# A change to a kernel

A Trainium2 kernel in raw Bass. Each change is traced through the code before it is run; then its result is given, and at the end why.

## The inputs

From the reference program:

~~~python
D_MODEL = 1024
BATCH = 1
SEQ = 256
DEPTH = 1
N_MEM = 256
EPS = 1e-6
NEG = -1e30
A_HEADS = 16
A_HEAD_DIM = 64
A_WIDTH = A_HEADS * A_HEAD_DIM
MOBA_BLOCK = 256
MOBA_TOPK = 3
MOBA_Q_CHUNK = 32
ROPE_THETA = 10000.0
B_HEADS = 8
B_KEY_DIM = 128
B_VAL_DIM = D_MODEL // B_HEADS
B_KEY_WIDTH = B_HEADS * B_KEY_DIM
B_VAL_WIDTH = B_HEADS * B_VAL_DIM
HGRN_CHUNK = 64
X_HEADS = 4
X_HEAD_DIM = D_MODEL // X_HEADS
FFN_HIDDEN = ((8 * D_MODEL + 3 * 256 - 1) // (3 * 256)) * 256
IN_WIDTHS = (A_WIDTH, A_WIDTH, A_WIDTH, B_KEY_WIDTH, B_KEY_WIDTH, B_VAL_WIDTH, B_VAL_WIDTH, D_MODEL, D_MODEL)
IN_WIDTH = A_WIDTH * 3 + B_KEY_WIDTH * 2 + B_VAL_WIDTH * 2 + D_MODEL * 2
DEPTH_2 = 2
CTX_LEN = 256
GRID_W = 64
N_MIXERS = 2
N_LAYERS_A = (DEPTH_2 + 1) // 2
N_LAYERS_B = DEPTH_2 // 2
BRANCH_WIDTH = D_MODEL
DA_HEAD_DIM = 64
DA_HEADS = BRANCH_WIDTH // (2 * DA_HEAD_DIM)
DA_QK_WIDTH = DA_HEADS * 2 * DA_HEAD_DIM
DA_IN_WIDTH = 2 * DA_QK_WIDTH + 2 * BRANCH_WIDTH
def setup_inputs(seed=0):
    out = dict(first_inputs(seed))
    for name, value in second_inputs(seed + 1).items():
        if name != "x":
            out[name + "_2"] = value
    return out
def setup_inputs(seed=0):
    import zlib
    import numpy as np
    out = dict(_drawn_inputs(seed))
    spreads = {}
    factors = {'norm_mix_g': 5.298,
     'hgrn_lb_logits': 2.695,
     'hgrn_norm_g': 7.691,
     'norm_x_g': 8.0,
     'norm_mem_g': 8.0,
     'norm_ffn_g': 3.948,
     'final_norm_g': 2.808,
     'ada_b_2': 2.678,
     'post_g_2': 2.721,
     'a_subln_g_2': 3.35,
     'b_qk_g_2': 8.0}
    for name, (base, spread) in spreads.items():
        noise = np.random.default_rng([zlib.crc32(name.encode()), seed]).standard_normal(out[name].shape)
        drawn = base * np.exp(spread * noise) if base else spread * noise
        out[name] = __import__('jax').numpy.asarray(drawn.astype(out[name].dtype))
    for name, factor in factors.items():
        out[name] = (out[name] * factor).astype(out[name].dtype)
    return out
~~~

## The kernel

This version passes the check below. Parts that the changes do not touch are left out, as marked.

~~~python
import math
from contextlib import ExitStack
import numpy as np
import concourse.bass as bass
from concourse import mybir
F32 = mybir.dt.float32
F32R = mybir.dt.float32r
I32 = mybir.dt.int32
U32 = mybir.dt.uint32
ALU = mybir.AluOpType
ACT = mybir.ActivationFunctionType
AX_X = mybir.AxisListType.X
P = 128
T = 256
D = 1024
DT = D // P
# ... lines 17 to 43 left out
RAW, HL, LOOK = 7, 4, 3
NLIN = 3
def program(nc, dram, out_dram):
    ctx = ExitStack()
    with ctx:
        base = 16512
        SLAB = DT * T * 4
# ... lines 51 to 61 left out
        at[0] += 14 * SLAB
        def slab(name, i, shape, dt=F32, extra=0):
            return place(name, [P] + shape, dt, slab0 + i * SLAB + extra)
        probs = place("probs", [P, 4, 512])
        probsT = place("probsT", [P, 2, 512])
        rot = place("rot", [P, 2, 512])
        rstd = place("rstd", [P, 2, 512])
        sqr = place("sqr", [P, 2, 512])
        ms = place("ms", [P, 40, 4])
        rt = ms
        mhalf = place("mhalf", [P, 1])
        ident = place("ident", [P, P])
        ones = place("ones", [P, P])
        causal = place("causal", [P, 2 * P])
        hmask_at = at[0]
        hmask = place("hmask", [P, LEVELS, P], U32)
        tab2 = place("tab2", [P, 4, T], F32, hmask_at)
        cs1 = place("cs1", [P, 2, T])
        cols = place("cols", [P, NCOLS])
        ada = place("ada", [P, 48, 2])
        stat = place("stat", [P, 4, 4, 2])
        lbt = place("lbt", [P, 4, 8])
        lamt = place("lamt", [P, 6])
        coef = place("coef", [P, 4, 8])
        assert at[0] <= 229368, at[0]
        xT = slab("xT", 0, [DT, T])
        XH, XL = slab("XH", 1, [DT, T], F32R), slab("XL", 2, [DT, T], F32R)
        Q, K = slab("Q", 3, [DT, T]), slab("K", 4, [DT, T])
        V = slab("V", 5, [2, D])
        qb, fb, og = slab("qb", 6, [DT, T]), slab("fb", 7, [DT, T]), slab("og", 9, [DT, T])
        ib = slab("ib", 8, [2, D])
        ga, gb = slab("ga", 10, [DT, T]), slab("gb", 11, [DT, T])
        AH, AL = slab("AH", 12, [DT, T], F32R), slab("AL", 13, [DT, T], F32R)
        memT = slab("memT", 0, [DT, T])
        MH, ML = slab("MH", 1, [DT, T], F32R), slab("ML", 2, [DT, T], F32R)
        kh = slab("kh", 3, [DT, T])
        decF, decB = slab("decF", 4, [4, T]), slab("decB", 4, [4, T], F32, SLAB // 2)
        qk = [slab("qk0", 5, [2, 4, T]), slab("qk1", 12, [2, 4, T])]
        KX, VX = slab("KX", 13, [DT, T]), slab("VX", 0, [2, D])
# ... lines 101 to 108 stand in the diff
        WH, WL = slab("WH", 12, [2, DT, T], F32R), slab("WL", 3, [2, DT, T], F32R)
        silu_c = slab("silu_c", 2, [DT, 32])
        adaT = slab("adaT", 0, [512])
        wideT = [slab("wideT0", 2, [4, 512]), slab("wideT1", 5, [4, 512])]
        Q2, K2 = slab("Q2", 10, [DT, 2 * T]), slab("K2", 8, [DT, 2 * T])
        V2 = slab("V2", 6, [4, D])
        ZH, ZL = slab("ZH", 8, [DT, 2 * T], F32R), slab("ZL", 6, [DT, 2 * T], F32R)
        Y2 = slab("Y2", 12, [DT, 2 * T])
        QB = slab("QB", 8, [DT, T])
        KB = slab("KB", 9, [GQ_KV, 2 * T])
        VB = slab("VB", 9, [4, GQ_KV * GQ_HD], F32, SLAB // 2)
        BH, BL = slab("BH", 6, [DT, T], F32R), slab("BL", 7, [DT, T], F32R)
        YB, ZB = slab("YB", 12, [DT, T]), slab("ZB", 13, [DT, T])
        W3H, W3L = slab("W3H", 10, [2, DT, T], F32R), slab("W3L", 3, [2, DT, T], F32R)
        sqr2 = slab("sqr2", 5, [4, T])
        def psum(name):
            return ctx.enter_context(nc.psum_tensor(name, [P, 512], F32))
        lin = [psum(f"lin{i}") for i in range(NLIN)]
        sc_bank = [psum("score0"), psum("score1")]
        pt_bank, o_bank, sum_bank = psum("pt_bank"), psum("o_bank"), psum("sum_bank")
        ada_bank = [sc_bank[0], sc_bank[1], pt_bank]
        hg_banks = [(sc_bank[0], sc_bank[1]), (pt_bank, o_bank)]
        def sem(name):
            return ctx.enter_context(nc.semaphore(name))
        w_landed = [sem(f"w_landed{i}") for i in range(RAW)]
        w_hi_ready, w_lo_ready = sem("w_hi_ready"), sem("w_lo_ready")
        w_used = sem("w_used")
        c_in, c_ready = sem("c_in"), sem("c_ready")
        ada_used, ada_out, ada_turned, ada_ready = (sem(n) for n in ("ada_used", "ada_out", "ada_turned", "ada_ready"))
        lin_out = [sem(f"lin_out{i}") for i in range(NLIN)]
        cols_in = sem("cols_in")
        pool_const = sem("pool_const")
        const_in, x_in, mem_in, x_again, ctx_in, tab_in = (sem(n) for n in
                                                            ("const_in", "x_in", "mem_in", "x_again", "ctx_in", "tab_in"))
        tables = sem("tables")
        tables_act = sem("tables_act")
        tables_pe = sem("tables_pe")
        sq_ready, sq_used = sem("sq_ready"), sem("sq_used")
        sq2_ready, sq2_used = sem("sq2_ready"), sem("sq2_used")
        ms_ready, rt_ready = sem("ms_ready"), sem("rt_ready")
        bc_ready, rstd_ready = sem("bc_ready"), sem("rstd_ready")
        op_hi, op_ready = sem("op_hi"), sem("op_ready")
        u_ready = sem("u_ready")
        res_ready = sem("res_ready")
        half_done = sem("half_done")
        gate_in, silu_done = sem("gate_in"), sem("silu_done")
        hg_dec, hg_k = sem("hg_dec"), sem("hg_k")
# ... lines 156 to 162 stand in the diff
        silu_2 = sem("silu_2")
        dve_chain, act_chain = sem("dve_chain"), sem("act_chain")
        stored = sem("stored")
        def col(name, i=0):
            return cols[:, COLS[name][0] + i:COLS[name][0] + i + 1]
        def colr(name):
            a, n = COLS[name]
            return cols[:, a:a + n]
        steps = []
# ... lines 172 to 178 stand in the diff
        pending = []
        defer = [False]
        def evac_pending():
            while pending:
                steps.append(("evac", pending.pop(0)))
        def lin_step(stage, t, kts, feat, op, width, evac, kind="split", part=None):
            pieces = []
            for tt in ([t] if feat else [t, t + 1]):
                k = 0
                while k < kts and part != 1:
                    n = min(DT, kts - k)
                    tile = {"stage": stage, "t": tt, "k": k, "n": n, "kind": kind, "i": len(tiles)}
                    tile["s"] = n_split[0]
                    n_split[0] += 1
                    tiles.append(tile)
                    pieces.append(tile)
                    k += n
            g = n_lin[0]
            n_lin[0] += 1
            stage_last[stage] = g
            slot = len(rot_uses)
            if evac[0] == "silu":
                rot_uses.append(("lin", g + 1))
                n_gate[0] += 1
            elif evac[0] == "zgate":
                n_z[0] += 1
                rot_uses.append(("z", n_z[0]))
            if part == 0:
                n_half[0] += 1
            pos = n_split[0]
            s = {"g": g, "pieces": pieces, "feat": feat, "op": op, "w": width, "evac": evac, "part": part,
                 "t": t, "stage": stage, "pos": pos, "kind": kind, "kts": kts, "half": n_half[0],
                 "slot": slot, "z": n_z[0], "gate": n_gate[0], "first_slot": None if feat or kind != "split" else (pos - 2) % HL}
            assert feat or (pos % 2 == 0)
            if evac[0] == "qk3":
# ... lines 214 to 219 stand in the diff
                pending.append(s)
        def together(stage, ts):
            members = [s for kind, s in steps if kind == "lin" and (s["stage"], s["t"]) in [(stage, t) for t in ts]]
            members = members[-len(ts):]
            for s in members:
                s["members"] = members
        def operand(H, L, wide=False, ops=None):
            return {"H": H, "L": L, "wide": wide, "ops": ops}
        def new_norm(n_in, W, bank=None):
            n = n_norm[0]
            n_norm[0] += 1
            return {"n": n, "inv": 1.0 / n_in, "w": W, "bank": bank or sum_bank, "own": bank is not None}
        def new_sq(N, k, src, tts, K):
            count = n_sq2 if N["own"] else n_sq
            m = count[0]
            count[0] += 1
            N["m"] = count[0]
            return {"N": N, "k": k, "src": src, "tts": tts, "K": K, "m": m}
        def own_sq(N, k, src, after):
            s = new_sq(N, k, src, N["w"] // P, DT)
            s["after"] = after
            steps.append(("sqa", s))
            own_late.append(s)
            assert len(own_late) <= 4
        def own_sums():
            while own_late:
                steps.append(("sqmm", own_late.pop(0)))
        def sq_step(N, k, src, K=DT, after=None, kind="sq"):
            s = new_sq(N, k, src, N["w"] // P, K)
            s["after"] = after
            s["pos"] = n_split[0]
            if kind == "sq":
                steps.append(("sq", s))
                return
            if k:
                steps.append(("sqmm", N["late"]))
            N["late"] = s
            steps.append(("sqa", s))
# ... lines 258 to 269 left out
        def gain_step(k, src, gain, H, L, after=None):
            n_op[0] += 1
            n_hi[0] += 1
            steps.append(("gain", {"k": k, "src": src, "gain": gain, "H": H, "L": L, "after": after, "op": n_op[0],
                                   "hi": n_hi[0], "pos": n_split[0]}))
        def shift_step(N, layer, st, src, H, L, pos=None):
            first = n_op[0]
            n_op[0] += DT
            n_hi[0] += DT
            for k in range(0, DT, 2):
                steps.append(("shift", {"N": N, "layer": layer, "st": st, "src": src, "H": H, "L": L, "op0": first,
# ... lines 281 to 295 left out
        def rope_step(dst, halves, cos, sin, after_g=None, after_res=None):
            steps.append(("rope", {"r": n_rope[0], "dst": dst, "half": halves, "cos": cos, "sin": sin,
                                   "after_g": after_g, "after_res": after_res, "slot": len(rot_uses)}))
# ... lines 299 to 301 left out
        def ada_some(k):
            for _ in range(k):
# ... lines 304 to 308 left out
                for half in range(2):
                    n = 2 * DT * g + 2 * kt + half
                    tile = {"stage": "ada", "t": n, "k": 0, "n": DT, "kind": "ada", "i": len(tiles), "a": n}
# ... lines 312 to 318 left out
        def attention(new_units, fill, fill_first=False):
            todo = []
            for cb in new_units:
                cb["c"] = len(combos)
                combos.append(cb)
                for u in cb["units"]:
                    u["u"] = len(units)
                    u["c"] = cb["c"]
                    u["bank"] = sc_bank[u["u"] % 2]
# ... lines 328 to 368 left out
        def feat8(stage, op, evac, width=T, kts=DT, fill=None):
            for t in range(8):
                lin_step(stage, t, kts, True, op, width, evac)
# ... lines 372 to 396 left out
        def head_a(h):
# ... lines 398 to 404 left out
            return {"units": [u], "blocks": [(0, 0), (128, 128), (256, 256)], "out": (r, 64),
                    "copies": [(slice(0, 384), probsT, slice(0, 384))],
                    "pv": [(0, 256, vh[0], (0, 256), True, False), (128, 128, vh[1], (256, 128), False, True)],
                    "first": h % 2 == 0, "last": h % 2 == 1,
# ... lines 409 to 412 left out
        def fill_w():
            for _ in range(3):
                if todo:
                    n, t, ev, feat = todo.pop(0)
                    lin_step(n, t, DT, feat, XW, T, ev)
# ... lines 418 to 449 left out
        for i in range(2 * ROUNDS):
# ... lines 451 to 454 left out
            if kv:
                n, t, ev, feat = kv.pop(0)
                lin_step(n, t, DT, feat, MW, T, ev)
# ... lines 458 to 480 left out
        def residual(stage, op, kts, gain, H, L, beside=None, ada_each=0):
            N = new_norm(D, T)
            ops = []
            for t in range(8):
                ada_some(ada_each)
                lin_step(stage, t, kts, True, op, T, ("add", hres))
                if t == 0 and beside:
                    beside()
                sq_step(N, t, hres[:, t, :], DT, ("g", lin_of[stage, t]), "late")
                if gain:
                    gain_step(t, hres[:, t, :], gain, H[:, t, :], L[:, t, :], ("g", n_lin[0] - 1))
                    ops.append(n_op[0])
            return N, operand(H, L, ops=ops) if gain else None
        def first_two(N, first, second):
            defer[0] = True
            first()
# ... lines 497 to 501 left out
        N3, op3 = residual("w_out", operand(GH, GL), DT, "norm_x", NH, NL)
# ... lines 503 to 509 left out
        def head_x(h):
# ... lines 511 to 518 left out
            return {"units": [u], "blocks": [(0, 0), (128, 256), (256, 128), (384, 384)], "out": (0, 128), "pv": pv,
                    "copies": [(slice(0, 512), probsT, slice(0, 512))], "first": True, "last": True,
# ... lines 521 to 527 left out
        N4, op4 = residual("wo_x", operand(CH, CL), DT, "norm_ffn", NH, NL)
        steps.append(("silu_c", {}))
        NP = [new_norm(D, T), new_norm(D, T)]
        for t in range(FT):
# ... lines 532 to 537 left out
            def gate():
                lin_step("gate", t, DT, True, op4, T, ("silu", None, N4))
            def up():
                lin_step("up", t, DT, True, op4, T, ("up", None, N4))
            if t == 0:
                first_two(N4, gate, up)
            else:
                gate()
                up()
# ... lines 547 to 571 left out
        def wide_2(stage, t, dst):
            lin_step(stage, t, DT, True, W2, 2 * T, ("act", dst))
# ... lines 574 to 586 left out
        def head_da(h):
            made = []
            vh = [V2[:, i, h * 128:h * 128 + 128] for i in range(4)]
            for part in range(3):
# ... lines 591 to 613 left out
                made.append({"units": us, "blocks": blocks, "out": (0, 128), "pv": pv, "copies": copies, "head": h,
                             "first": True, "last": True, "evac": ("copy", Q2[:, h, :], 512), "need_v": h // 2 * 2})
# ... lines 616 to 664 left out
        def gate_half(st, t):
            half = slice(st * T, (st + 1) * T)
            n_z[0] += 1
            rot_uses.append(("z", n_z[0]))
            steps.append(("zgate", {"t": t, "z": n_z[0], "slot": len(rot_uses) - 1, "g": lin_of["z_2", t], "w": T,
                                    "silu": n_z[0], "raw": K2[:, :, half], "O": Q2[:, :, half], "H": ZH[:, :, half],
                                    "L": ZL[:, :, half]}))
# ... lines 672 to 719 left out
        for t, N in enumerate(q_norms):
            N["bank"], N["col"] = pt_bank, 4 * t
# ... lines 722 to 756 left out
        def head_gq(h):
            kv_ = h // (GQ_HEADS // GQ_KV)
            made = []
            for part in range(2):
# ... lines 761 to 767 left out
                made.append({"units": [u], "blocks": [(kt * 128, kt * 128) for kt in range(4)], "out": (0, 128),
                             "pv": pv, "copies": [(slice(0, 512), wideT[h % 2][:, :, part * 128:part * 128 + 128], None)],
                             "head": h, "first": True, "last": True, "evac": ("copy", QB[:, h, :], T)})
# ... lines 771 to 773 left out
        def gate_3(t):
            n_z[0] += 1
            rot_uses.append(("z", n_z[0]))
            steps.append(("zgate", {"t": t, "z": n_z[0], "slot": len(rot_uses) - 1, "g": lin_of["z_3", t], "w": T,
                                    "silu": n_z[0], "raw": ZB, "O": QB, "H": BH, "L": BL, "heads": heads_gq + t + 1}))
# ... lines 779 to 822 left out
        w_out_pos = max(s["pos"] for k, s in steps if k == "lin" and s["stage"] == "w_out")
        def after_lin(eng, g):
            for b in range(NLIN):
                uses = len(range(b, g + 1, NLIN))
                if uses:
                    eng.wait_ge(lin_out[b], uses)
        def lin_done(eng, s):
            if s["part"] == 0:
                eng.wait_ge(half_done, s["half"])
            else:
                eng.wait_ge(w_used, s["pos"])
        def source_ready(eng, after, first):
# ... lines 835 to 842 left out
            elif after[0] == "g":
                after_lin(eng, after[1])
# ... lines 845 to 859 left out
        def rot_free(eng, slot):
            if slot >= 2:
                kind, n = rot_uses[slot - 2]
# ... lines 863 to 870 left out
        def _(sp):
            sp.dma_start(cols[:, :], dram["cols"]).then_inc(cols_in, 16)
            sp.dma_start(xT[:, :, :], dram["xT"]).then_inc(x_in, 16)
            for name, dst in (("positions", rot[:, 0, 0:T].bitcast(I32)), ("ident", ident[:, :]),
                              ("ones", ones[:, :]), ("causal", causal[:, :]), ("hmask", hmask[:, :, :])):
                sp.dma_start(dst, dram[name]).then_inc(const_in, 16)
            def load(tile):
# ... lines 878 to 886 left out
                sp.dma_start(raw[:, i % RAW, 0:n], dram[tile["stage"]][tile["t"], :, tile["k"] * P:tile["k"] * P + n])\
# ... lines 888 to 895 left out
        def _(pe):
# ... lines 897 to 911 left out
            def begin(s):
                begun.append(s["g"])
                products(s, range(DT // 2))
            def products(s, ks):
                g = s["g"]
                bank = lin[g % NLIN]
                if g >= NLIN:
                    pe.wait_ge(lin_out[g % NLIN], g // NLIN)
                if s["stage"] in ("br_attn", "wo_x"):
                    pe.wait_ge(heads_out, s["groups"])
                if s["stage"] == "w_out":
                    after_lin(pe, stage_last["br_hgrn"])
                if s["stage"] == "ffn_out":
                    after_lin(pe, stage_last["up"])
                op, W = s["op"], s["w"]
                H, L, wide = op["H"], op["L"], op["wide"]
                new = op["ops"] is not None and op not in seen_op
                if new:
                    seen_op.append(op)
                two_streams = len(H.shape) == 4
                def moving(X, k):
                    return (X[:, :, k, :] if wide else X[:, 0, k, :]) if two_streams else X[:, k, :]
                def tokens(X, k, tt):
                    if two_streams:
                        return X[:, tt // 2, k, tt % 2 * P:(tt % 2 + 1) * P]
                    return X[:, k, tt * P:(tt + 1) * P]
                for tile in s["pieces"]:
                    pe.wait_ge(w_hi_ready, tile["s"] + 1)
                    pe.wait_ge(w_lo_ready, tile["s"] + 1)
                    slot = tile["s"] % HL
                    if not s["feat"]:
                        continue
                    for k in range(tile["n"]) if ks is None else ks:
                        wh = w_hi[:, slot, k * P:(k + 1) * P]
                        wl = w_lo[:, slot, k * P:(k + 1) * P]
                        kk = tile["k"] + k
                        first, final = kk == 0, kk == s["kts"] - 1
                        if new:
# ... lines 950 to 957 stand in the diff
                if s["feat"]:
                    return
                slot = s["first_slot"]
                tts = range(2) if s["part"] is None else range(2 * s["part"], 2 * s["part"] + 2)
                for tt in tts:
                    o = bank[:, tt % 2 * 2 * P:(tt % 2 + 1) * 2 * P]
                    for k in range(DT):
                        wh = w_hi[:, slot:slot + 2, k * P:(k + 1) * P]
                        wl = w_lo[:, slot:slot + 2, k * P:(k + 1) * P]
                        xh, xl = tokens(H, k, tt), tokens(L, k, tt)
                        nc.tensor.matmul(o, xh, wh, start=(k == 0), stop=False)
                        nc.tensor.matmul(o, xh, wl, start=False, stop=False)
                        last = nc.tensor.matmul(o, xl, wh, start=False, stop=(k == DT - 1))
                if s["part"] == 0:
                    last.then_inc(half_done, 1)
                else:
                    last.then_inc(w_used, 2)
            def side_by_side(members):
                first = members[0]
                op, W = first["op"], first["w"]
                H, L, wide = op["H"], op["L"], op["wide"]
                if op["ops"] is not None:
                    seen_op.append(op)
                for s in members:
                    if s["g"] >= NLIN:
                        pe.wait_ge(lin_out[s["g"] % NLIN], s["g"] // NLIN)
                    pe.wait_ge(w_hi_ready, s["pieces"][0]["s"] + 1)
                    pe.wait_ge(w_lo_ready, s["pieces"][0]["s"] + 1)
                def moving(X, k):
                    if len(X.shape) == 4:
                        return X[:, :, k, :] if wide else X[:, 0, k, :]
                    return X[:, k, :]
                for k in range(DT):
                    if op["ops"] is not None:
                        pe.wait_ge(op_ready, op["ops"][k])
                    if "gates" in first:
                        pe.wait_ge(gate_used, first["gates"] + k + 1)
                    for s in members:
                        slot = s["pieces"][0]["s"] % HL
                        bank = lin[s["g"] % NLIN]
                        wh = w_hi[:, slot, k * P:(k + 1) * P]
                        wl = w_lo[:, slot, k * P:(k + 1) * P]
                        nc.tensor.matmul(bank[:, 0:W], wh, moving(H, k), start=k == 0, stop=False)
                        nc.tensor.matmul(bank[:, 0:W], wh, moving(L, k), start=False, stop=False)
                        last = nc.tensor.matmul(bank[:, 0:W], wl, moving(H, k), start=False, stop=k == DT - 1)
# ... lines 1003 to 1024 left out
            def sq(s):
                own, bank = s["N"]["own"], s["N"]["bank"]
# ... lines 1027 to 1038 left out
                for tt in range(s["tts"]):
                    src = sqr2[:, s["m"] % 4, tt * P:(tt + 1) * P] if own else sqr[:, s["m"] % 2, tt * P:(tt + 1) * P]
                    last = nc.tensor.matmul(bank[:, c0 + 2 * tt:c0 + 2 * tt + 2], src, ones[:, 0:2], start=(s["k"] == 0 and tt == 0),
                                            stop=(s["k"] == s["K"] - 1 and tt == s["tts"] - 1))
                last.then_inc(sq2_used if own else sq_used, 1)
            def bc(s):
# ... lines 1045 to 1050 left out
                for tt in range(s["tts"]):
                    last = nc.tensor.matmul(s["N"]["bank"][:, tt * P:(tt + 1) * P],
# ... lines 1053 to 1055 left out
            def score(u):
# ... lines 1057 to 1069 left out
                if "need_q" in u:
                    after_lin(pe, lin_of["q_x", u["need_q"]])
                elif "need_g" in u:
                    after_lin(pe, u["need_g"])
                for c0, w, q_, k_, st, sp_ in u["mm"]:
                    last = nc.tensor.matmul(u["bank"][:, c0:c0 + w], q_, k_, start=st, stop=sp_)
# ... lines 1076 to 1085 left out
            def values(cb):
                pe.wait_ge(pt_ready, cb["c"] + 1)
                if "need_v" in cb:
                    after_lin(pe, lin_of["v_2", cb["need_v"]])
                if cb["first"] and cb["g0"]:
                    pe.wait_ge(heads_out, cb["g0"])
                r0, m = cb["out"]
                for c0, w, v_, b, st, sp_ in cb["pv"]:
                    moving = probsT[:, cb["c"] % 2, b[0]:b[0] + b[1]] if isinstance(b, tuple) else b
                    last = nc.tensor.matmul(o_bank[r0:r0 + m, c0:c0 + w], v_, moving, start=st, stop=sp_)
# ... lines 1096 to 1121 left out
            def hvalues(s):
                grp = s["grp"]
                after_lin(pe, stage_last["g_b"])
# ... lines 1125 to 1177 left out
        def _(act):
            chained = [0]
            split_done = [0]
            scal = nc.scalar
            def chain(ins):
                chained[0] += 1
                ins.then_inc(act_chain, 1)
                act.wait_ge(act_chain, chained[0])
            def split(upto, stream):
                for i in range(split_done[0], min(upto, len(splits))):
# ... lines 1188 to 1194 left out
                    scal.copy(w_hi[:, i % HL, 0:n], raw[:, tile["i"] % RAW, 0:n]).then_inc(w_hi_ready, 1)
                    split_done[0] = i + 1
            def setup(s):
                act.wait_ge(tables, 1)
                scal.activation(cs1[:, :, :], cs1[:, :, :], ACT.Sin).then_inc(tables_act, 1)
                act.wait_ge(tables_pe, 1)
                scal.activation(lamt[:, 2:4], sum_bank[:, 0:2], ACT.Exp).then_inc(tables_act, 1)
                act.wait_ge(tables, 4)
                scal.activation(lbt[:, 1:3, :], lbt[:, 1:3, :], ACT.Exp).then_inc(tables_act, 1)
            def silu_c_(s):
                act.wait_ge(c_in, 16)
                scal.activation(silu_c[:, :, :], silu_c[:, :, :], ACT.Silu).then_inc(c_ready, 1)
            def adaout(s):
                act.wait_ge(ada_used, 2 * DT * (s["g"] + 1))
                if s["g"]:
                    act.wait_ge(ada_turned, s["g"])
                scal.copy(adaT[:, :], ada_bank[s["g"]][:, :]).then_inc(ada_out, 1)
            def silu(s):
                if s["evac"][0] == "silu":
                    after_lin(act, s["g"])
                    r = rot[:, s["slot"] % 2, 0:s["w"]]
                    scal.activation(r, r, ACT.Silu).then_inc(silu_done, 1)
            def square(s, src, W):
                m = s["m"]
                if s["N"]["own"]:
                    if m >= 4:
                        act.wait_ge(sq2_used, m - 3)
                    scal.activation(sqr2[:, m % 4, 0:W], src, ACT.Square).then_inc(sq2_ready, 1)
                    return
                if m >= 2:
                    act.wait_ge(sq_used, m - 1)
                dst = sqr[:, m % 2, 0:W]
                if len(src.shape) == 3:
                    dst = dst.rearrange("p (h t) -> p h t", h=src.shape[1])
                scal.activation(dst, src, ACT.Square).then_inc(sq_ready, 1)
            def sq(s):
                source_ready(act, s["after"], s["k"] == 0)
                square(s, s["src"], s["N"]["w"])
            def linear(s):
# ... lines 1234 to 1239 stand in the diff
                elif ev[0] == "tok":
                    lin_done(act, s)
                    cs = slice(t * P, (t + 2) * P)
                    if ev[3] is None:
                        a = 0 if s["part"] is None else 2 * s["part"]
                        scal.copy(ev[1][:, a:a + 2, cs], bank[:, :].rearrange("p (t n) -> p t n", t=2)).then_inc(free, 1)
                    else:
                        n = ev[3]["n"]
                        act.wait_ge(rt_ready, ev[3]["rti"] + 1)
                        for tt in range(2):
                            ins = scal.activation(ev[1][:, tt, cs], bank[:, tt * 2 * P:(tt + 1) * 2 * P], ACT.Copy,
                                                  scale=rt[:, n, tt:tt + 1])
                        ins.then_inc(free, 1)
                elif ev[0] == "silu" and not s["later"]:
                    silu(s)
                elif ev[0] == "zgate":
                    lin_done(act, s)
                    rot_free(act, s["slot"])
                    scal.activation(rot[:, s["slot"] % 2, 0:W], bank[:, 0:W], ACT.Silu).then_inc(free, 1)
                elif ev[0] == "qk3":
                    lin_done(act, s)
                    square(s["sq"], bank[:, 0:W], W)
                    scal.activation(ev[1][:, t, 0:W], bank[:, 0:W], ACT.Copy, scale=col(*ev[2])).then_inc(free, 1)
            def zgate(s):
                after_lin(act, s["g"])
                rot_free(act, s["slot"])
                if "heads" in s:
                    scal.activation(rot[:, s["slot"] % 2, 0:s["w"]], s["raw"][:, s["t"], :], ACT.Tanh, scale=0.5).then_inc(silu_2, 1)
                else:
                    scal.activation(rot[:, s["slot"] % 2, 0:s["w"]], s["raw"][:, s["t"], :], ACT.Silu).then_inc(silu_2, 1)
            def gates_(s):
                after_lin(act, s["g"])
                for a in s["silu"]:
                    scal.activation(a[:, :, :], a[:, :, :], ACT.Silu).then_inc(gates_ready, 1)
                for a in s["sig"]:
                    scal.activation(a[:, :, :], a[:, :, :], ACT.Sigmoid).then_inc(gates_ready, 1)
            def gain(s):
# ... lines 1277 to 1280 left out
                scal.activation(s["H"], s["src"], ACT.Copy, scale=col(s["gain"], s["k"])).then_inc(op_hi, 1)
            def shift(s):
                if s["pos"]:
                    act.wait_ge(w_used, s["pos"])
                for k in range(s["k0"], s["k0"] + 2):
                    act.wait_ge(u_ready, s["u0"] + k + 1)
                    scal.activation(s["H"][:, s["st"], k, :], probs[:, k % 2, 0:T], ACT.Identity,
                                    bias=ada[:, 24 * s["layer"] + k, s["st"]:s["st"] + 1]).then_inc(op_hi, 1)
            def rope(s):
                if s["after_g"] is not None:
                    after_lin(act, s["after_g"])
                if s["after_res"]:
                    act.wait_ge(res_ready, s["after_res"])
                r, hf = s["slot"], s["half"]
                rot_free(act, r)
                for p0 in range(0, P, 2 * hf):
                    scal.mul(rot[p0:p0 + hf, r % 2, 0:T], s["dst"][p0 + hf:p0 + 2 * hf, :], -1.0)
                    ins = scal.copy(rot[p0 + hf:p0 + 2 * hf, r % 2, 0:T], s["dst"][p0:p0 + hf, :])
                ins.then_inc(rot_ready, 1)
            def score(u):
# ... lines 1301 to 1304 left out
                for j, (c0, w, mask) in enumerate(u["segs"]):
                    dst = probs[:, i % 4, c0:c0 + w]
                    ins = scal.activation(dst, dst if mask is not None else u["bank"][:, c0:c0 + w], ACT.Exp,
# ... lines 1308 to 1311 left out
            def transp(cb):
# ... lines 1313 to 1315 left out
                for src, dst, cs in cb["copies"]:
# ... lines 1317 to 1321 left out
                    scal.copy(dst, src).then_inc(pt_ready, 1)
            def hvalues(s):
                for j in range(2):
                    act.wait_ge(hg_pv, 2 * s["grp"] + j + 1)
                    a = 4 * s["grp"] + 2 * j
                    scal.copy(qb[:, a:a + 2, :], sc_bank[j][:, :].rearrange("p (h t) -> p h t", h=2))\
# ... lines 1328 to 1347 left out
        def _(dve):
# ... lines 1349 to 1351 left out
            def chain(ins):
                chained[0] += 1
                ins.then_inc(dve_chain, 1)
                dve.wait_ge(dve_chain, chained[0])
# ... lines 1356 to 1368 left out
            def setup(s):
                dve.wait_ge(const_in, 80)
                vec.tensor_scalar(lamt[:, 5:6], col("subln"), 1.0 - LAM_INIT, None, ALU.mult)
                chain(vec.tensor_copy(cs1[:, 0, :], rot[:, 0, 0:T].bitcast(I32)))
                chain(vec.tensor_scalar(rot[:, 1, 0:T], cs1[:, 0, :], col("invfreq"), None, ALU.mult))
                for j, shift in ((0, 0.25), (1, 0.0)):
                    ang, turns, dst = rot[:, 1, 0:T], rot[:, 1, T:2 * T], cs1[:, j, :]
# ... lines 1376 to 1380 left out
                    if j == 0:
                        chain(vec.tensor_scalar(dst, dst, math.pi / 2, None, ALU.add))
                    chain(vec.tensor_scalar(dst, dst, PI_F, -PI_F, ALU.min, ALU.max)) if j == 0 else \
                        vec.tensor_scalar(dst, dst, PI_F, -PI_F, ALU.min, ALU.max).then_inc(tables, 1)
                lam0 = COLS["lam"][0]
                lp = cols[0:64, lam0:lam0 + 4].rearrange("p (a b) -> p a b", b=2)
                vec.tensor_tensor(lamt[0:64, 0:2], lp[:, :, 0], lp[:, :, 1], ALU.mult).then_inc(tables, 1)
                l0 = cols[:, COLS["lb"][0]:COLS["lb"][0] + 8]
                l1 = cols[:, COLS["lb"][0] + 8:COLS["lb"][0] + 16]
                chain(vec.tensor_tensor(lbt[:, 0, :], l0, l1, ALU.max))
                vec.tensor_sub(lbt[:, 1, :], l0, lbt[:, 0, :]).then_inc(tables, 1)
                vec.tensor_sub(lbt[:, 2, :], l1, lbt[:, 0, :]).then_inc(tables, 1)
                dve.wait_ge(tables_act, 3)
                chain(vec.tensor_add(lbt[:, 0, :], lbt[:, 1, :], lbt[:, 2, :]))
                chain(vec.reciprocal(lbt[:, 0, :], lbt[:, 0, :]))
                chain(vec.tensor_mul(lbt[:, 0, :], lbt[:, 0, :], lbt[:, 1, :]))
                chain(vec.tensor_scalar(lbt[:, 3, :], lbt[:, 0, :], -1.0, 1.0, ALU.mult, ALU.add))
                chain(vec.tensor_sub(lamt[:, 4:5], lamt[:, 3:4], lamt[:, 2:3]))
                vec.tensor_scalar(lamt[:, 4:5], lamt[:, 4:5], -LAM_INIT, None, ALU.add).then_inc(tables, 1)
            def two_parts(H, L, src):
                chain(vec.tensor_copy(H, src))
                return vec.tensor_sub(L, src, H.bitcast(F32))
            def r_of(N, w):
                dve.wait_ge(rstd_ready, N["r"] + 1)
                return rstd[:, N["r"] % 2, 0:w]
            def linear(s):
                if not s["later"]:
                    evacuate(s)
            def evacuate(s):
                if "bc" in s:
                    bc(s["bc"])
                g, ev, t, W = s["g"], s["evac"], s["t"], s["w"]
                bank = lin[g % NLIN]
                free = lin_out[g % NLIN]
                if ev[0] in ("act", "tok", "qk3"):
                    return
                lin_done(dve, s)
                if ev[0] == "R":
# ... lines 1419 to 1430 stand in the diff
                    after_lin(dve, g)
                    r = rot[:, s["slot"] % 2, 0:W]
                    chain(vec.tensor_mul(r, r, O_[:, t, 0:W]))
                    two_parts(H[:, t, :], L[:, t, :], r).then_inc(gate_used, 1)
                elif ev[0] == "gate_a":
                    dve.wait_ge(gates_ready, 5)
                    vec.tensor_mul(ga[:, t, :], ga[:, t, :], bank[:, 0:W]).then_inc(free, 1)
                elif ev[0] == "gate_b":
                    chain(vec.tensor_mul(gb[:, t, :], gb[:, t, :], bank[:, 0:W]))
                    chain(vec.tensor_add(gb[:, t, :], gb[:, t, :], ga[:, t, :]))
                    two_parts(GH[:, t, :], GL[:, t, :], gb[:, t, :]).then_inc(free, 1)
                elif ev[0] == "add":
                    dve.wait_ge(x_again, 16)
                    vec.tensor_add(ev[1][:, t, :], ev[1][:, t, :], bank[:, 0:W]).then_inc(free, 1)
            def zgate(s):
                dve.wait_ge(silu_2, s["silu"])
                t, r = s["t"], rot[:, s["slot"] % 2, 0:s["w"]]
                if "heads" in s:
                    dve.wait_ge(heads_out, s["heads"])
                    chain(vec.scalar_tensor_tensor(r, r, 1.0, s["raw"][:, t, :], ALU.add, ALU.mult))
                    chain(vec.scalar_tensor_tensor(r, r, 0.5, s["O"][:, t, :], ALU.mult, ALU.mult))
                else:
                    chain(vec.tensor_mul(r, r, s["O"][:, t, :]))
                two_parts(s["H"][:, t, :], s["L"][:, t, :], r).then_inc(gate_used, 1)
            def rt_(s):
                w = s["tts"]
                dve.wait_ge(sq2_used if s["N"]["own"] else sq_used, s["N"]["m"])
                if "many" in s:
                    q = s["many"]
                    sums = s["N"]["bank"][:, 0:2 * w * q].rearrange("p (q t two) -> p q t two", t=w, two=2)[:, :, :, 0]
                    vec.tensor_scalar(ms[:, s["n"]:s["n"] + q, 0:w], sums, s["N"]["inv"], EPS, ALU.mult, ALU.add)\
                        .then_inc(ms_ready, 1)
                    return
                sums = s["N"]["bank"][:, 0:2 * w].rearrange("p (t two) -> p t two", two=2)[:, :, 0]
                vec.tensor_scalar(ms[:, s["n"], 0:w], sums, s["N"]["inv"], EPS, ALU.mult, ALU.add).then_inc(ms_ready, 1)
            def bc(s):
                N = s["N"]
                dve.wait_ge(bc_ready, s["r"] + 1)
                vec.tensor_copy(rstd[:, s["r"] % 2, 0:s["w"]], N["bank"][:, 0:s["w"]]).then_inc(rstd_ready, 1)
# ... lines 1470 to 1475 left out
            def gain(s):
                dve.wait_ge(op_hi, s["hi"])
                vec.scalar_tensor_tensor(s["L"], s["src"], col(s["gain"], s["k"]), s["H"].bitcast(F32), ALU.mult,
                                         ALU.subtract).then_inc(op_ready, 1)
            def shift(s):
                r = r_of(s["N"], T)
# ... lines 1482 to 1492 left out
                for k in range(k0, k0 + (3 if k0 == DT - 2 else 2)):
# ... lines 1494 to 1498 left out
                    if k:
                        j = k - 1
                        dve.wait_ge(op_hi, s["hi0"] + k)
                        vec.scalar_tensor_tensor(s["L"][:, st, j, :], probs[:, j % 2, 0:T], ada[:, j0 + j, st:st + 1],
                                                 s["H"][:, st, j, :].bitcast(F32), ALU.add, ALU.subtract)\
# ... lines 1504 to 1512 left out
            def post(s):
                k, st = s["k"], s["st"]
                r = r_of(s["N"], T)
                if k == 0:
                    after_lin(dve, s["g"])
# ... lines 1518 to 1526 left out
            def final(s):
                k = s["k"]
                if k == 0:
                    after_lin(dve, stage_last["ffn_out"])
                vec.scalar_tensor_tensor(X2[:, k, :], hres[:, k, :], col("final", k), r_of(s["N"], T), ALU.mult,
                                         ALU.mult).then_inc(res_ready, 1)
            def headn(s):
                w = s["N"]["w"]
                r = r_of(s["N"], w)
                if s["gain"] is None:
                    after_lin(dve, s["g"])
# ... lines 1538 to 1543 left out
            def hgate(s):
                pr = s["pr"]
                r = r_of(s["N"], 512)
# ... lines 1547 to 1552 left out
                two = slice(2 * pr, 2 * pr + 2)
                chain(vec.tensor_mul(qb[:, two, :], qb[:, two, :], og[:, two, :]))
                two_parts(HH[:, two, :], HLo[:, two, :], qb[:, two, :]).then_inc(op_ready, 1)
            def rope(s):
                r = rot[:, s["slot"] % 2, 0:T]
# ... lines 1558 to 1563 left out
            def score(u):
# ... lines 1565 to 1568 left out
                for j, (c0, w, mask) in enumerate(u["segs"]):
                    src = u["bank"][:, c0:c0 + w]
# ... lines 1571 to 1606 left out
            def values(cb):
# ... lines 1608 to 1610 left out
                ev = cb["evac"]
                if ev[0] == "split":
                    for H, L, cs in ev[1]:
                        ins = vec.tensor_copy(H, o_bank[:, cs])
                    chain(ins)
                    for H, L, cs in ev[1]:
                        ins = vec.tensor_sub(L, o_bank[:, cs], H.bitcast(F32))
                    ins.then_inc(heads_out, 1)
                else:
                    vec.tensor_copy(ev[1], o_bank[:, 0:ev[2]]).then_inc(heads_out, 1)
            def hprep(s):
                dve.wait_ge(gates_ready, 3)
# ... lines 1623 to 1627 left out
            def hform(s):
# ... lines 1629 to 1632 left out
                if i == 1:
                    after_lin(dve, g_br_attn)
# ... lines 1635 to 1725 left out
def kernel(**inputs):
# ... lines 1727 to 1730 left out
    vec = np.zeros((P, NCOLS), np.float32)
# ... lines 1732 to 1756 left out
    cut(a["w_ffn_in"][0], ("gate", "up"), [FFN] * 2)
# ... lines 1758 to 1775 left out
~~~

## The check

Each version is built for the chip and then run in the instruction-level simulator with its race detector on. The run must end, and the outputs must be finite and agree with the reference within bounds. A version can fail by a data race, a semaphore race, a deadlock, NaN or inf, wrong values, a read of memory that it has not written, or a refusal by the build. The simulator fills memory that was never written with NaN and refuses most reads of bytes that still belong to an earlier tile.

## Change 1, to the kernel above

~~~diff
--- before.py
+++ after.py
@@ -101,8 +101,10 @@
         HH, HLo = slab("HH", 7, [DT, T], F32R), slab("HLo", 8, [DT, T], F32R)
         GH, GL = slab("GH", 1, [DT, T], F32R), slab("GL", 2, [DT, T], F32R)
         hres = slab("hres", 3, [DT, T])
-        NH, NL = slab("NH", 5, [DT, T], F32R), slab("NL", 6, [DT, T], F32R)
+        NHL = slab("NHL", 5, [2, DT, T], F32R)
+        NH, NL = NHL[:, 0, :, :], NHL[:, 1, :, :]
         QX = slab("QX", 7, [DT, T])
+        catb = slab("catb", 0, [2, T], F32, SLAB // 2)
         CH, CL = slab("CH", 8, [DT, T], F32R), slab("CL", 9, [DT, T], F32R)
         FH, FL = slab("FH", 7, [FT, T], F32R), slab("FL", 10, [FT, T], F32R)
         X2, XC = slab("X2", 0, [DT, T]), slab("XC", 1, [DT, T])
@@ -156,7 +158,7 @@
         rot_ready, roped = sem("rot_ready"), sem("roped")
         scored, maxed, exped, probs_ready = (sem(n) for n in ("scored", "maxed", "exped", "probs_ready"))
         transposed, pt_ready, pv_done, heads_out = (sem(n) for n in ("transposed", "pt_ready", "pv_done", "heads_out"))
-        gates_ready = sem("gates_ready")
+        gates_ready, cat_ready = sem("gates_ready"), sem("cat_ready")
         hg_qk, hg_scored, hg_taken, hg_att, hg_pv, hg_out = (sem(n) for n in
                                                              ("hg_qk", "hg_scored", "hg_taken", "hg_att", "hg_pv", "hg_out"))
         gate_used = sem("gate_used")
@@ -172,7 +174,7 @@
         tiles = []
         n_lin = [0]
         n_split = [0]
-        n_z = [0]
+        n_z, n_cat = [0], [0]
         rot_uses = []
         stage_last = {}
         lin_of = {}
@@ -214,6 +216,9 @@
                 s["sq"] = new_sq(evac[3], 0, None, width // P, 1)
                 lin_sq[0] = s["sq"]
             s["later"] = defer[0]
+            if stage in ("gate", "up"):
+                n_cat[0] += 1
+                s["cat"] = n_cat[0]
             steps.append(("lin", s))
             lin_of[stage, t] = g
             if defer[0]:
@@ -950,8 +955,12 @@
                             pe.wait_ge(op_ready, op["ops"][kk])
                         if "gates" in s:
                             pe.wait_ge(gate_used, s["gates"] + kk + 1)
-                        nc.tensor.matmul(bank[:, 0:W], wh, moving(H, kk), start=first, stop=False)
-                        nc.tensor.matmul(bank[:, 0:W], wh, moving(L, kk), start=False, stop=False)
+                        if s["stage"] in ("gate", "up"):
+                            nc.tensor.matmul(bank[:, :].rearrange("p (two n) -> p two n", two=2), wh, NHL[:, :, kk, :],
+                                             start=first, stop=False)
+                        else:
+                            nc.tensor.matmul(bank[:, 0:W], wh, moving(H, kk), start=first, stop=False)
+                            nc.tensor.matmul(bank[:, 0:W], wh, moving(L, kk), start=False, stop=False)
                         last = nc.tensor.matmul(bank[:, 0:W], wl, moving(H, kk), start=False, stop=final)
                     if ks is None or ks[-1] == DT - 1:
                         last.then_inc(w_used, 1)
@@ -1234,6 +1243,11 @@
                 g, ev, t, W = s["g"], s["evac"], s["t"], s["w"]
                 bank = lin[g % NLIN]
                 free = lin_out[g % NLIN]
+                if "cat" in s:
+                    lin_done(act, s)
+                    if s["cat"] > 2:
+                        after_lin(act, g - 2)
+                    scal.copy(catb[:, s["cat"] % 2, :], bank[:, W:2 * W]).then_inc(cat_ready, 1)
                 if ev[0] == "act":
                     lin_done(act, s)
                     scal.copy(ev[1][:, t, 0:W], bank[:, 0:W]).then_inc(free, 1)
@@ -1419,12 +1433,18 @@
                     vec.tensor_mul(ev[1][:, t, :], bank[:, 0:W], r_of(ev[2], W)).then_inc(free, 1)
                 elif ev[0] == "silu":
                     rot_free(dve, s["slot"])
-                    vec.tensor_mul(rot[:, s["slot"] % 2, 0:W], bank[:, 0:W], r_of(ev[2], W)).then_inc(free, 1)
+                    r = rot[:, s["slot"] % 2, 0:W]
+                    dve.wait_ge(cat_ready, s["cat"])
+                    chain(vec.tensor_add(r, catb[:, s["cat"] % 2, :], bank[:, 0:W]))
+                    vec.tensor_mul(r, r, r_of(ev[2], W)).then_inc(free, 1)
                 elif ev[0] == "up":
+                    u = catb[:, s["cat"] % 2, :]
+                    dve.wait_ge(cat_ready, s["cat"])
+                    chain(vec.tensor_add(u, u, bank[:, 0:W]))
                     dve.wait_ge(silu_done, s["gate"])
                     r = rot[:, (s["slot"] - 1) % 2, 0:W]
                     chain(vec.tensor_mul(r, r, r_of(ev[2], W)))
-                    chain(vec.tensor_mul(r, r, bank[:, 0:W]))
+                    chain(vec.tensor_mul(r, r, u))
                     two_parts(FH[:, t, :], FL[:, t, :], r).then_inc(free, 1)
                 elif ev[0] == "zgate":
                     O_, H, L = ev[1:]
~~~

### Trace

1. The hunks, in order.
   - Hunk 1: NH and NL become views of one tensor, NHL `[2, DT, T]`, at slab 5. `catb [2, T]` is placed in slab 0 at `SLAB // 2`.
   - Hunk 2: semaphore `cat_ready`.
   - Hunk 3: counter `n_cat`.
   - Hunk 4: each gate or up lin gets `s["cat"]`, counted from 1.
   - Hunk 5 (PE): for gate and up, one 512-column matmul of wh against both halves of NHL fills the whole lin bank; wl times H still goes to columns 0:W.
   - Hunk 6 (ACT): copies `bank[:, W:2 * W]` into `catb[cat % 2]` and increments `cat_ready`.
   - Hunk 7 (DVE): gate and up add the catb half to the bank's first half, then multiply as before.

2. Addresses. SLAB is 8 * 256 * 4 = 8192 bytes. NHL covers two slabs, 5 and 6: half 0 is the old NH and half 1 the old NL, byte for byte. catb is 2 * 256 * 4 = 2048 bytes, at bytes 4096 to 6144 of slab 0. No space is added, since both stand in existing slabs.

3. Do the NH views still index correctly? The passing code uses an integer index to drop a dimension (`X[:, 0, k, :]`, `lbt[:, 0, :]`) and indexes views again (`s["raw"][:, s["t"], :]` on `K2[:, :, half]`). So NH has shape [P, 8, 256], `two_streams` is false for it, and `X[:, k, :]` picks the k-th row. `H[:, t, :]` in `gain_step` and `.bitcast(F32)` on that slice act on a view as they did before. The `op not in seen_op` comparison meets the same view object in op3 and op4 and then differs in `ops`. This closes on the printed indexing.

4. Who else owns bytes 4096 to 6144 of slab 0? The names there are xT, memT, VX, adaT and X2.
   - VX[:, 1, :] covers these bytes. PE reads it in the cross-attention values. The first catb write follows `lin_done(act, s)`, which is `w_used >= pos` raised by gate 0's last matmul. The Trainium skill's TensorE page says matmuls start and complete in program order, so every VX read is finished.
   - adaT is 512 * 4 = 2048 bytes, at 0 to 2048, so ada work during the FFN does not touch catb.
   - X2 is written by DVE `final` after `after_lin(dve, stage_last["ffn_out"])`. The last catb reader is DVE itself in up 21, through a chained multiply.
   - FH has FT = 2816 / 128 = 22 rows of 1024 bytes, so it runs from slab 7 to 9.75, and FL from 10 to 12.75. Neither meets slab 0.

5. Is the wide matmul legal? The moving operand is `NHL[:, :, kk, :]`, [128, 2, 256], which is 512 columns. The output is 512 fp32, exactly one 2 KiB bank, in the same (two, n) order. The wide operands of the passing code already stream `X[:, :, k, :]` with 512 columns in F32R. Partition steps stay in dim 0 on both sides.

6. Is accumulation right? At kk = 0, start clears the bank's bits and writes all 512 columns. wl * H then adds into 0:256 with start False, where the bit was just set. For kk = 1 to 7 the wide matmul adds to both halves. Columns 0:256 end as wh*H + wl*H and 256:512 as wh*L; their sum is the former result apart from rounding order. Does the second half lack a stop? Only the last wl matmul has `stop=final`, on 0:W. The PSUM page states that `last_mm` behaves like flag 0, and `sq` already stops only on its last token tile's columns while all are read. Start falls once per bank, so no second group clears the first.

7. Does PE read NL before it is written? `op_ready` at `op["ops"][kk]` is awaited before both streams for the new operand. That increment is DVE's write of L, which itself waits on `op_hi`. So row kk of both halves is present. Later gate and up lins reuse an operand already awaited by PE.

8. Can ACT and DVE collide on the bank? ACT waits `lin_done`, copies 256:512 and increments `cat_ready` on completion. DVE gate waits `cat_ready >= cat` before `tensor_add(r, catb, bank)`. DVE up waits the same before its first bank read. So the reads of one bank are ordered. PE reuses the bank only after `lin_out[g % 3]`, raised by DVE after both reads. The printed order closes the collision.

9. Ring of catb. cat 1 (gate 0) uses slot 1, cat 2 (up 0) slot 0, cat 3 (gate 1) slot 1. Cat 3 waits `after_lin(act, g - 2)`, which is gate 0 evacuated. gate raises free on the multiply after the chained add that read catb. up raises it on `two_parts`, after chained use of u. A middle trip, cat 20 (up 9), waits for up 8 through g - 2. The last, cat 44 (up 21), waits for up 20. If another lin stood between them, g - 2 would name a later lin than the catb reader, which would still be covered by `after_lin` of all lower g. Overwriting early is excluded either way.

10. `cat_ready` has one incrementing engine, ACT, in strict FIFO order, and it climbs from 1 to 44. Each DVE wait names the number of its own copy. In the first pair both copies may be done before DVE evacuates: catb slots 1 and 0 hold them separately, so neither is lost. No reset is present.

11. Deferred first pair: is there a deadlock? ACT now blocks at gate 0 and up 0 on `w_used`. PE needs their split weights and NH rows, and free lin banks held by earlier lins. The gain steps and squares come earlier in the residual's step list. Then the evac steps let DVE do gate 0, ACT silu, DVE up 0. Gate 1's `after_lin(g - 2)` needs gate 0's evacuation. The lines of `first_two` and the ACT split lookahead are left out, so their exact placement is not shown. The existing "act" evacuations already make ACT wait `lin_done` at the lin's own step, so splits for that step must precede it. Nothing printed forms a cycle.

12. Non-deferred trips: for gate 5, ACT copies and then in `silu` waits for DVE's free. DVE needs cat_ready, which is already issued, then rot_free for the slot used by gate 3, which up 3 has consumed. For up 5, ACT's copy waits up 4's evacuation, which needs silu_done 5, issued earlier on ACT. No circle closes.

13. Could a gate or up lin take `side_by_side`, which would leave 256:512 unwritten? That path needs `members`; gate 0 and up 0 are different stages emitted as a pair. No printed call groups them, but the dispatch is left out. `begin` uses `products`, which carries the new branch for k 0 to 3 and again for 4 to 7.

14. New operands: ACT reads PSUM and writes SBUF fp32. DVE's adds take one PSUM input and one SBUF input, which the PSUM page's limit of one PSUM tensor input permits. The in-place add on u is elementwise over identical addresses, chained before its reader.

15. Weighing. No fault was found in the printed lines. The riskiest new access is ACT's read of the bank's upper half beside DVE's read of the lower half; `dve.wait_ge(cat_ready, s["cat"])` closes it. What remains is the unseen order of the deferred pair. The forecast is a pass.

Verdict before the run: it passes the check (chance of passing: 83 in 100).

### Result

The version passed the check. It also gave the right result on a Trainium2 chip.

## Why change 1 passed

A near version read memory that it had not written, or went out of bounds:

~~~text
RuntimeError: Attempt to read data for sbuf tensor NHL_102 (id: 59) accessed memory that's potentially conflicting with
  - NH_100 (line 57, 
~~~

From that version to this one (the hunks that bear on the fault; 3 others are left out):

~~~diff
--- before.py
+++ after.py
@@ -102,7 +102,8 @@
         GH, GL = slab("GH", 1, [DT, T], F32R), slab("GL", 2, [DT, T], F32R)
         hres = slab("hres", 3, [DT, T])
-        NH, NL = slab("NH", 5, [DT, T], F32R), slab("NL", 6, [DT, T], F32R)
         NHL = slab("NHL", 5, [2, DT, T], F32R)
+        NH, NL = NHL[:, 0, :, :], NHL[:, 1, :, :]
         QX = slab("QX", 7, [DT, T])
+        catb = slab("catb", 0, [2, T], F32, SLAB // 2)
         CH, CL = slab("CH", 8, [DT, T], F32R), slab("CL", 9, [DT, T], F32R)
         FH, FL = slab("FH", 7, [FT, T], F32R), slab("FL", 10, [FT, T], F32R)
@@ -1240,4 +1244,9 @@
                 bank = lin[g % NLIN]
                 free = lin_out[g % NLIN]
+                if "cat" in s:
+                    lin_done(act, s)
+                    if s["cat"] > 2:
+                        after_lin(act, g - 2)
+                    scal.copy(catb[:, s["cat"] % 2, :], bank[:, W:2 * W]).then_inc(cat_ready, 1)
                 if ev[0] == "act":
                     lin_done(act, s)
@@ -1426,10 +1435,10 @@
                     rot_free(dve, s["slot"])
                     r = rot[:, s["slot"] % 2, 0:W]
-                    chain(vec.tensor_copy(r, bank[:, W:2 * W]))
-                    chain(vec.tensor_add(r, r, bank[:, 0:W]))
+                    dve.wait_ge(cat_ready, s["cat"])
+                    chain(vec.tensor_add(r, catb[:, s["cat"] % 2, :], bank[:, 0:W]))
                     vec.tensor_mul(r, r, r_of(ev[2], W)).then_inc(free, 1)
                 elif ev[0] == "up":
-                    u = rot[:, s["slot"] % 2, 0:W]
-                    chain(vec.tensor_copy(u, bank[:, W:2 * W]))
+                    u = catb[:, s["cat"] % 2, :]
+                    dve.wait_ge(cat_ready, s["cat"])
                     chain(vec.tensor_add(u, u, bank[:, 0:W]))
                     dve.wait_ge(silu_done, s["gate"])
~~~

The change could most easily have broken at the new PE read `NHL[:, :, kk, :]`, because the bytes it reads are written through NH and NL. The line that keeps it right is `NH, NL = NHL[:, 0, :, :], NHL[:, 1, :, :]`: the writers' names are now views of the tensor that PE reads, so each H and L row is written as part of NHL.

The near version kept NH and NL as slabs of their own at 5 and 6 and laid NHL over the same bytes. Its message names that pair: a read of "sbuf tensor NHL_102" meets memory "potentially conflicting with" NH_100. The rule comes from the check and the message: most reads under one tensor of bytes written under another placed over them are refused. The addresses were the same in both versions, so this refusal concerns ownership, not values. How the near version behaves on a chip is not shown here.

The near version also differs in how the bank's second half is moved: DVE copied it into rot, where now ACT copies it into catb. The message says nothing about that path. In the passing version, `dve.wait_ge(cat_ready, s["cat"])` orders DVE's read of the bank and of catb after ACT's copy, and `after_lin(act, g - 2)` protects the catb slot.

The trace in hindsight. The forecast was right. Steps 2, 3 and 7 decided it: the views cover the same bytes and both rows are written before the matmul. They compared bytes and order, but never asked under which tensor name the bytes were written, which is the point the near version failed on.

Step 12 is false in one detail: "DVE needs cat_ready, which is already issued, then rot_free". The code calls `rot_free(dve, s["slot"])` first; no cycle follows from that.

Step 11 rested on the left-out lines of `first_two`. Step 13 rested on the left-out dispatch, and its "again for 4 to 7" on a call that is not printed, since `begin` passes only `range(DT // 2)`. The pass settles these doubts for this kernel.

To carry over. When one wide operand replaces two adjacent tensors, check that the writers reach the bytes through views of the tensor the reader names; most reads of bytes last written under a separately placed tensor at equal addresses are refused by this check.
